# A change to a kernel

A Trainium2 kernel in Tile for eight cores. Each change is traced through the code before it is run; then its result is given, and at the end why.

## The inputs

From the reference program:

~~~python
D_MODEL = 1024
BATCH = 1
SEQ = 512
DEPTH = 1
FOX_HEADS = 8
FOX_HEAD_DIM = D_MODEL // 16
GLA_HEADS = 4
GLA_HEAD_K = D_MODEL // 16
GLA_HEAD_V = D_MODEL // 8
GLA_GATE_RANK = 16
GLA_GATE_TAU = 16.0
GLA_CHUNK = 64
Q_BLOCK = 128
FOX_W = FOX_HEADS * FOX_HEAD_DIM
GLA_KW = GLA_HEADS * GLA_HEAD_K
GLA_VW = GLA_HEADS * GLA_HEAD_V
D_MIX = FOX_W + GLA_VW
IN_SPLITS = (FOX_W, FOX_W, FOX_W, FOX_HEADS, GLA_KW, GLA_KW, GLA_VW, GLA_VW, GLA_GATE_RANK)
D_IN = FOX_W * 3 + FOX_HEADS + GLA_KW * 2 + GLA_VW * 2 + GLA_GATE_RANK
N_MEM = 256
MEM_HEADS = 4
MEM_HEAD_DIM = D_MODEL // MEM_HEADS
D_FF = 2816
MACARON_W = 0.5
RMS_EPS = 1e-6
kernel_name = "fox_gla_hymba_macaron_sandwich_layer"
_drawn_inputs = setup_float32
def setup_float32(seed: int = 0) -> dict:
    key = jax.random.key(0)
    ks = jax.random.split(key, 24)
    L = DEPTH
    return {
        "x": jax.random.normal(ks[0], (BATCH, SEQ, D_MODEL), jnp.float32),
        "mem": jax.random.normal(ks[1], (BATCH, N_MEM, D_MODEL), jnp.float32),
        "ffn1_g_pre": _gain(ks[2], (L, D_MODEL)),
        "ffn1_w_gu": _normal(ks[3], (L, D_MODEL, 2 * D_FF), D_MODEL ** -0.5),
        "ffn1_w_down": _normal(ks[4], (L, D_FF, D_MODEL), D_FF ** -0.5),
        "ffn1_g_post": _gain(ks[5], (L, D_MODEL)),
        "mix_g_pre": _gain(ks[6], (L, D_MODEL)),
        "mix_w_in": _normal(ks[7], (L, D_MODEL, D_IN), D_MODEL ** -0.5),
        "mix_w_a2": _normal(ks[8], (L, GLA_GATE_RANK, GLA_KW), GLA_GATE_RANK ** -0.5),
        "mix_b_a": _normal(ks[9], (L, GLA_KW), 0.1),
        "mix_b_f": _normal(ks[10], (L, FOX_HEADS), 0.1),
        "mix_g_gla": _gain(ks[11], (L, GLA_VW)),
        "mix_w_out": _normal(ks[12], (L, D_MIX, D_MODEL), D_MIX ** -0.5),
        "mix_g_post": _gain(ks[13], (L, D_MODEL)),
        "mem_g_pre": _gain(ks[14], (L, D_MODEL)),
        "mem_g_kv": _gain(ks[15], (L, D_MODEL)),
        "mem_w_q": _normal(ks[16], (L, D_MODEL, D_MODEL), D_MODEL ** -0.5),
        "mem_w_kv": _normal(ks[17], (L, D_MODEL, 2 * D_MODEL), D_MODEL ** -0.5),
        "mem_w_o": _normal(ks[18], (L, D_MODEL, D_MODEL), D_MODEL ** -0.5),
        "mem_g_post": _gain(ks[19], (L, D_MODEL)),
        "ffn2_g_pre": _gain(ks[20], (L, D_MODEL)),
        "ffn2_w_gu": _normal(ks[21], (L, D_MODEL, 2 * D_FF), D_MODEL ** -0.5),
        "ffn2_w_down": _normal(ks[22], (L, D_FF, D_MODEL), D_FF ** -0.5),
        "ffn2_g_post": _gain(ks[23], (L, D_MODEL)),
    }
def setup_float32(seed=0):
    import zlib
    import numpy as np
    out = dict(_drawn_inputs(seed))
    spreads = {}
    factors = {'ffn1_g_pre': 3.118,
     'ffn1_g_post': 4.366,
     'mix_b_a': 2.702,
     'mix_b_f': 4.321,
     'mix_g_gla': 5.984,
     'mix_g_post': 3.968,
     'mem_g_pre': 5.087,
     'mem_g_kv': 3.385,
     'mem_g_post': 17.116,
     'ffn2_g_pre': 31.357,
     'ffn2_g_post': 45.922}
    for name, (base, spread) in spreads.items():
        noise = np.random.default_rng([zlib.crc32(name.encode()), seed]).standard_normal(out[name].shape)
        drawn = base * np.exp(spread * noise) if base else spread * noise
        out[name] = __import__('jax').numpy.asarray(drawn.astype(out[name].dtype))
    for name, factor in factors.items():
        out[name] = (out[name] * factor).astype(out[name].dtype)
    return out
def setup_inputs():
    return {k: jnp.asarray(v).astype(jnp.bfloat16) for k, v in setup_float32(0).items()}
~~~

## The kernel

This version passes the check below.

~~~python
import numpy as np
import ml_dtypes
from concourse import mybir, bass
BF = mybir.dt.bfloat16
F32 = mybir.dt.float32
F16 = mybir.dt.float16
F32R = mybir.dt.float32r
ACT = mybir.ActivationFunctionType
ALU = mybir.AluOpType
EPS = 1e-6
G8 = [list(range(8))]
C4 = ("core_a", "core_b")
C8 = ("core_a", "core_b", "hbm")
def input_shard_spec():
    return {
        "x": (None, C8, None),
        "mix_w_a2": (None, None, C4),
        "mix_b_a": (None, C4),
        "mix_b_f": (None, C8),
    }
def consts():
    i = np.arange(128)
    cmask = np.where(i[None, :] > i[:, None], 1e30, 0.0).astype(ml_dtypes.bfloat16)
    same = (i[:, None] // 64) == (i[None, :] // 64)
    gmask = np.where(same & (i[:, None] <= i[None, :]), 1.0, 0.0).astype(ml_dtypes.bfloat16)
    pair = ((i[:, None] % 64) == (i[None, :] % 64)).astype(np.float32) / 1024.0
    return np.eye(128).astype(np.float16), np.concatenate([cmask, gmask], axis=1), pair
def kernel(tc, ins, outs):
    nc = tc.nc
    with (
        tc.sbuf_pool(name="sb", bufs=1) as sb,
        tc.psum_pool(name="ps", bufs=1) as ps,
        tc.manual_schedule(engines={mybir.EngineType.PE, mybir.EngineType.SP, mybir.EngineType.DVE, mybir.EngineType.Activation, mybir.EngineType.Pool}),
    ):
        build(tc, nc, ins, outs, sb, ps)
def build(tc, nc, ins, outs, sb, ps):
    V, S, P, T, SP = nc.vector, nc.scalar, nc.gpsimd, nc.tensor, nc.sync
    lo, hi = slice(0, 64), slice(64, 128)
    uid = [0]
    def nm(s):
        uid[0] += 1
        return f"{s}_{uid[0]}"
    def tl(shape, dt, name, tag=None):
        return sb.tile(shape, dt, name=name, tag=tag or name)
    def psb(b, shape=None, dt=F32):
        return ps.tile(shape or [128, 512], dt, name=nm("p"), tag=f"b{b}")
    def after(inst, dep):
        tc.add_manual_dep(inst.ins, dep.ins.name, mybir.DependencyInfo(mybir.DependencyClass.Sync, mybir.DependencyReason.DATA), reason="pace")
    hr = [tl([128, 8, 64], F16, f"hr{t}") for t in range(3)]
    ur = [tl([128, 8, 2, 64], F16, f"ur{j}") for j in range(4)]
    yr = [tl([128, 8, 256], F16, f"yr{j}") for j in range(2)]
    orc = tl([128, 8, 64], F16, "orc")
    kvr = tl([128, 8, 512], F16, "kvr")
    id_np, msk_np, pair_np = consts()
    id_d = nc.inline_tensor(id_np, name="idc")
    msk_d = nc.inline_tensor(msk_np, name="mskc")
    pair_d = nc.inline_tensor(pair_np, name="pairc")
    id16t = tl([128, 128], F16, "id16t")
    msk = tl([128, 256], BF, "msk")
    pairt = tl([128, 128], F32R, "pairt")
    id16, cmask, gmask, pair = id16t[:], msk[:, 0:128], msk[:, 128:256], pairt[:]
    mhalf = tl([128, 256], F32, "mhalf")
    V.memset(mhalf[:], -0.5)
    warm = tl([128, 1], F32, "warm")
    V.memset(warm[:], 0.0)
    def preload(func):
        S.activation(warm[:], warm[:], func)
    zer = tl([128, 512], BF, "zer")
    V.memset(zer[:], 0.0)
    def heat(n, b):
        d = psb(b)
        for _ in range(n):
            T.matmul(d[:], lhsT=zer[:, 0:128], rhs=zer[:], start=True, stop=True)
    heat(7, 6)
    x_d = ins["x"][0]
    xown = tl([128, 512], BF, "xown")
    for h in range(2):
        SP.dma_start(out=xown[h * 64:(h + 1) * 64, :], in_=x_d[:, h * 512:(h + 1) * 512])
    S.dma_start(out=id16t[:], in_=id_d[:])
    S.dma_start(out=pairt[:].bitcast(F32), in_=pair_d[:])
    g1row = tl([8, 128], BF, "g1row")
    S.dma_start(out=g1row[:], in_=ins["ffn1_g_pre"][0].rearrange("(k p) -> k p", p=128))
    preload(ACT.Silu)
    gnames = ["mix_g_pre", "mem_g_pre", "mem_g_kv", "ffn2_g_pre"]
    gi = {"mix": 0, "mem": 8, "kv": 16, "ffn2": 24, "gla": 32}
    gain_rows = tl([40, 128], BF, "gain_rows")
    V.memset(gain_rows[32:40, :], 0.0)
    def load_gu(name, dep=None):
        w = tl([128, 2, 8, 352], BF, name, "gu")
        src = ins[name][0].rearrange("(k p) (g n) -> p g k n", p=128, g=2)
        for g in range(2):
            for k in range(0, 8, 4):
                ld = SP.dma_start(out=w[:, g, k:k + 4], in_=src[:, g, k:k + 4, bass.ds(pid * 352, 352)])
                if dep is not None and g == k == 0:
                    after(ld, dep)
        return w
    def load_down(name, t):
        src = ins[name][0].rearrange("(R h) n -> h R n", R=8)
        m = 128 if t < 2 else 96
        w = tl([128, 8, 1024], BF, f"{name}{t}", f"dn{t}")
        return w, [(lambda a=a: SP.dma_start(out=w[0:m, a:a + 2, :], in_=src[t * 128:t * 128 + m, a:a + 2, :])) for a in range(0, 8, 2)]
    def load_gain_bc(name, tag):
        g = tl([128, 512], BF, name, tag)
        for h in range(2):
            SP.dma_start(out=g[h * 64:(h + 1) * 64, :], in_=ins[name][0:1, h * 512:(h + 1) * 512].broadcast_to([64, 512]))
        return g
    dn1, dn1_go = zip(*(load_down("ffn1_w_down", t) for t in range(3)))
    dn1_go = [g for t in dn1_go for g in t]
    dn1_go[0]()
    pid = SP.partition_id()
    head = pid // 2
    gu1 = load_gu("ffn1_w_gu")
    win_s = ins["mix_w_in"][0].rearrange("(k p) n -> p k n", p=128)
    wa = tl([128, 8, 128], BF, "wa")
    wb = tl([128, 8, 128], BF, "wb")
    wv = tl([128, 8, 128], BF, "wv")
    wz = tl([128, 8, 1], BF, "wz")
    wga = tl([128, 8, 16], BF, "wga")
    wd = tl([128, 8, 128], BF, "wd")
    wa2 = tl([16, 64], BF, "wa2")
    bfa = tl([128, 1], BF, "bfa")
    ones = tl([128, 64], F16, "ones")
    P.memset(ones[:], 1.0)
    at = tl([128, 4, 128], F16, "at")
    P.memset(at[:], 0.0)
    vz = tl([128, 4, 2, 64], F16, "vz")
    P.memset(vz[:], 0.0)
    reset = tl([128, 512], F32, "reset")
    P.memset(reset[:], 1.0)
    P.memset(reset[hi, :].rearrange("p (c t) -> p c t", c=8)[:, :, 0:1], 0.0)
    def gains(rows, n, name, b):
        gps = psb(b, [128, n], F32)
        T.matmul(gps[:], lhsT=rows[:], rhs=id16[0:n, 0:n], start=True, stop=True)
        g = tl([128, n], F32, name)
        V.tensor_copy(g[:], gps[:])
        return g
    def rsqrt(ssq, scale, eps, parts=slice(0, 128), w=1, tag=""):
        v = tl([128, w], F32, nm("rv"), f"rv{w}{tag}")
        r = tl([128, w], F32, nm("rr"), f"rr{w}{tag}")
        V.tensor_scalar(out=v[parts, :], in0=ssq, scalar1=scale, scalar2=eps, op0=ALU.mult, op1=ALU.add)
        P.tensor_tensor(out=r[parts, :], in0=v[parts, :], in1=mhalf[parts, 0:w], op=ALU.pow)
        return r
    def norm_T(ts, g, dst, banks, name):
        ssq = tl([128, 2], F32, nm("ssq"), name)
        for i, t in enumerate(ts):
            sq = tl([128, 1024], BF, nm("sq"), ["qd", "kd"][i])
            if i == 0:
                S.activation(sq[:], t[:], ACT.Square, accum_out=ssq[:, 0:1])
            else:
                V.tensor_tensor_reduce(out=sq[:], in0=t[:], in1=t[:], scale=1.0, scalar=0.0, op0=ALU.mult, op1=ALU.add, accum_out=ssq[:, 1:2])
        yield
        r = rsqrt(ssq[:], 1.0 / 1024, EPS, w=2, tag=name)
        yield
        drs = []
        for i in range(2):
            dr = tl([128, 128], F16, nm("dr"), f"dr{i}")
            V.tensor_scalar(out=dr[:], in0=id16, scalar1=r[:, i:i + 1], scalar2=None, op0=ALU.mult)
            drs.append(dr)
        yield
        pts = [psb(banks[b], [128, 2, 256]) for b in range(4)]
        for b in range(4):
            for kk in range(2):
                k = b * 2 + kk
                for i in range(2):
                    T.matmul(pts[b][:, kk, i * 128:(i + 1) * 128], lhsT=ts[i][:, k * 128:(k + 1) * 128], rhs=drs[i][:], start=True, stop=True)
        yield
        g, = g
        for b in range(4):
            if b % 2 == 0:
                V.tensor_tensor(out=dst[:, b * 2:b * 2 + 2, :], in0=pts[b][:], in1=g[:, b * 2:b * 2 + 2].unsqueeze(2).broadcast_to([128, 2, 256]), op=ALU.mult)
            else:
                for kk in range(2):
                    k = b * 2 + kk
                    S.activation(dst[:, k, :], pts[b][:, kk, :], ACT.Copy, scale=g[:, k:k + 1])
        yield
    g1T = tl([128, 8], F32, "g1T")
    st0 = tl([128, 2], F32R, "st0")
    sq0 = tl([128, 512], BF, "sq0", "junk")
    S.activation(sq0[:, 0:256], xown[:, 0:256], ACT.Square, accum_out=st0[:].bitcast(F32)[:, 0:1])
    V.tensor_tensor_reduce(out=sq0[:, 256:512], in0=xown[:, 256:512], in1=xown[:, 256:512], scale=1.0, scalar=0.0, op0=ALU.mult, op1=ALU.add, accum_out=st0[:].bitcast(F32)[:, 1:2])
    with tc.collective(
        replica_groups=G8,
        shared_outs=[t[:] for t in hr] + [u[:] for u in ur + yr] + [orc[:], kvr[:]],
        sems=22,
    ) as cc:
        sem = iter(cc.sems)
        def send(dst, src, **kw):
            s = next(sem)
            inc = cc.remote_dma_broadcast_einops(dst, src, remote_sem=s, **kw)
            cc.wait_inc(s, inc, acquire=[dst])
        KS = [0, 4, 1, 5, 2, 6, 3, 7]
        slot = {k: s for s, k in enumerate(KS)}
        def urv(k):
            s = slot[k]
            return ur[s // 2][:, :, s % 2, :]
        def ffn_gu(gu, extra={}):
            marks = []
            for t in range(3):
                m = 128 if t < 2 else 96
                pgu = [psb(2 * t), psb(2 * t + 1)]
                for ka, kb in [(0, 2), (2, 4), (4, 6), (6, 8)] if t == 0 else [(0, 8)]:
                    mms = []
                    for g in range(2):
                        for j, k in list(enumerate(KS))[ka:kb]:
                            mm = T.matmul(pgu[g][0:m, :], lhsT=gu[:, g, k, t * 128:t * 128 + m], rhs=urv(k), start=(j == 0), stop=(j == 7))
                        mms.append(mm)
                sg = tl([128, 512], F32, nm("sg"), "sg")
                hs = tl([128, 8, 64], F16, nm("hs"), f"hs{t}")
                S.activation(sg[0:m, :], pgu[0][0:m, :], ACT.Silu)
                hw = V.scalar_tensor_tensor(out=hs[0:m].rearrange("p s k -> p (s k)"), in0=pgu[1][0:m, :], scalar=1.0 / 64, in1=sg[0:m, :], op0=ALU.mult, op1=ALU.mult)
                send(hr[t][0:m], hs[0:m], rearrange="R p S k -> S p R k")
                marks.append((mms[0], mms[1], hw))
                if t in extra:
                    extra[t]()
            return marks
        def own_mm(halves, lhsT, rhs, first, last):
            for c in range(2):
                for h in range(2):
                    T.matmul(halves[c][h * 64:(h + 1) * 64, :], lhsT=lhsT, rhs=rhs[:, h * 512 + c * 256:h * 512 + c * 256 + 256], start=first, stop=last)
        def ffn_down(dn):
            f = [psb(6, [128, 256]), psb(7, [128, 256])]
            n = 0
            for t in range(3):
                m = 128 if t < 2 else 96
                for r in range(8):
                    own_mm(f, hr[t][0:m, r, :], dn[t][0:m, r, :], n == 0, n == 23)
                    n += 1
            return f
        def total(b, cols, w):
            tot = psb(b, [128, w])
            for i, c in enumerate(cols):
                T.matmul(tot[:], lhsT=pair, rhs=c, start=(i == 0), stop=(i == len(cols) - 1))
            return tot
        def power(src, eps, name):
            v = tl([128, 1], F32, nm(name), nm(name + "v"))
            V.tensor_scalar(out=v[:], in0=src, scalar1=eps, scalar2=None, op0=ALU.add)
            r = tl([128, 1], F32, nm(name), name)
            P.tensor_tensor(out=r[:], in0=v[:], in1=mhalf[:, 0:1], op=ALU.pow)
            return v, r
        def turn_send(h, r2, g, banks, gather):
            dr = tl([128, 128], F16, nm("dr"), "dr0")
            V.tensor_scalar(out=dr[:], in0=id16, scalar1=r2[:], scalar2=None, op0=ALU.mult)
            uT = tl([128, 8, 64], F16, nm("uT"), "uT")
            pts = []
            for c in range(4):
                pt = psb(banks[c], [128, 2, 64])
                T.matmul(pt[:].rearrange("p h t -> p (h t)"), lhsT=h[:, c * 128:(c + 1) * 128], rhs=dr[:], start=True, stop=True)
                pts.append(pt)
            last = None
            for c in range(4):
                last = V.tensor_tensor(
                    out=uT[:, 2 * c:2 * c + 2, :],
                    in0=pts[c][:],
                    in1=g.rearrange("p (h c) -> p c h", h=2)[:, c, :].unsqueeze(2).broadcast_to([128, 2, 64]),
                    op=ALU.mult,
                )
                if gather:
                    send(ur[c][:].rearrange("p r k t -> p r (k t)"), uT[:, 2 * c:2 * c + 2, :].rearrange("p k t -> p (k t)"), repeat="R p f -> S p R f")
            return uT, last
        def post_pre(f, res, ms, gpost, ff, tag, g, banks, gather=True, fill=None, heats=(2, 2, 2, 2), hb=5):
            st = tl([128, 4], F32R, nm("st"), "st")
            sf = st[:].bitcast(F32)
            fg = tl([128, 512], F32, nm("fg"), "ptmp")
            for c in range(2):
                junk = tl([128, 512], BF, nm("junk"), "junk")
                S.activation(junk[:, 0:256], f[c][:], ACT.Square, scale=2.0 if ff else 1.0, accum_out=sf[:, c:c + 1])
                o = slice(256 - c * 256, 512 - c * 256)
                V.tensor_tensor(out=fg[:, o], in0=f[1 - c][:], in1=gpost[:, o], op=ALU.mult)
            heat(heats[0], hb)
            tot = total(banks[0], [st[:, 0:1], st[:, 1:2]], 1)
            heat(heats[1], hb)
            junk = tl([128, 512], BF, nm("junk"), "junk")
            S.activation(junk[:], fg[:], ACT.Square, accum_out=sf[:, 2:3])
            junk2 = tl([128, 512], BF, nm("junk"), "junk2")
            V.tensor_tensor_reduce(out=junk2[:], in0=fg[:], in1=res[:], scale=2.0, scalar=0.0, op0=ALU.mult, op1=ALU.add, accum_out=sf[:, 3:4])
            _, r = power(tot[:], EPS / 1024 if ff else EPS, "r1")
            tot2 = total(banks[1], [st[:, 2:4]], 2)
            s2 = tl([128, 2], F32, nm("s2"), "s2")
            V.tensor_copy(s2[:], tot2[:])
            q1 = tl([128, 1], F32, nm("q1"), "q1")
            q2 = tl([128, 1], F32, nm("q2"))
            V.tensor_scalar(out=q1[:], in0=s2[:, 0:1], scalar1=r[:], scalar2=s2[:, 1:2], op0=ALU.mult, op1=ALU.add)
            V.tensor_scalar(out=q2[:], in0=q1[:], scalar1=r[:], scalar2=ms[:], op0=ALU.mult, op1=ALU.add)
            r2 = tl([128, 1], F32, nm("r2"), "r2")
            P.tensor_tensor(out=r2[:], in0=q2[:], in1=mhalf[:, 0:1], op=ALU.pow)
            h = tl([128, 512], F16, nm("h"), tag)
            V.scalar_tensor_tensor(out=h[:], in0=fg[:], scalar=r[:], in1=res[:], op0=ALU.mult, op1=ALU.add)
            heat(heats[2], hb)
            if fill is not None:
                fill()
            uT, last = turn_send(h, r2, g, banks[2:], gather)
            heat(heats[3], hb)
            return h, q2, uT, last
        wgaT = tl([16, 8, 128], BF, "wgaT", "tb")
        nbfa = tl([128, 1], F32, "nbfa")
        def fold():
            for j in range(2):
                gtp = psb(6 + j, [16, 4, 128])
                for k in range(4):
                    T.matmul(gtp[:, k, :], lhsT=wga[:, 4 * j + k, :], rhs=id16, start=True, stop=True)
                S.copy(wgaT[:, 4 * j:4 * j + 4, :], gtp[:])
        def fold_end():
            gep = psb(0, [128, 8, 64])
            for k in range(8):
                T.matmul(gep[:, k, :], lhsT=wgaT[:, k, :], rhs=wa2[:], start=True, stop=True)
            S.copy(wd[:, :, 64:128], gep[:])
            S.copy(wd[:, :, 0:64], wz[:].broadcast_to([128, 8, 64]))
            P.tensor_scalar(out=nbfa[:], in0=bfa[:], scalar1=-1.0, scalar2=None, op0=ALU.mult)
            preload(ACT.Softplus)
        gT = tl([128, 40], F32, "gT")
        def all_gains():
            gps = psb(7, [128, 40])
            T.matmul(gps[:], lhsT=gain_rows[:], rhs=id16[0:40, 0:40], start=True, stop=True)
            V.tensor_copy(gT[:], gps[:])
        tot0 = total(0, [st0[:, 0:1], st0[:, 1:2]], 1)
        gps = psb(1, [128, 8])
        T.matmul(gps[:], lhsT=g1row[:], rhs=id16[0:8, 0:8], start=True, stop=True)
        msx, rx = power(tot0[:], EPS, "r1")
        V.tensor_copy(g1T[:], gps[:])
        heat(3, 6)
        _, sent0 = turn_send(xown, rx, g1T[:], [2, 3, 4, 5], True)
        heat(5, 6)
        after(dn1_go[1](), sent0)
        for go in dn1_go[2:4]:
            go()
        SP.dma_start(out=wa2[:], in_=ins["mix_w_a2"][0])
        SP.dma_start(out=bfa[lo, :], in_=ins["mix_b_f"][0:1, 0:1].broadcast_to([64, 1]))
        SP.dma_start(out=bfa[hi, :], in_=ins["mix_b_a"][0].rearrange("(p o) -> p o", o=1))
        for j, n in enumerate(gnames):
            SP.dma_start(out=gain_rows[j * 8:(j + 1) * 8, :], in_=ins[n][0].rearrange("(k p) -> k p", p=128))
        SP.dma_start(out=gain_rows[32:40, 64:128], in_=ins["mix_g_gla"][0].rearrange("(k p) -> k p", p=64))
        marks = ffn_gu(gu1, {1: all_gains})
        gp_ffn1 = tl([128, 512], BF, "ffn1_g_post", "gpa")
        after(dn1_go[4](), marks[0][2])
        dn1_go[5]()
        after(dn1_go[6](), marks[1][0])
        after(dn1_go[7](), marks[1][2])
        for h in range(2):
            SP.dma_start(out=gp_ffn1[h * 64:(h + 1) * 64, :], in_=ins["ffn1_g_post"][0:1, h * 512:(h + 1) * 512].broadcast_to([64, 512]))
        dn1_go[8]()
        after(dn1_go[9](), marks[2][0])
        after(dn1_go[10](), marks[2][2])
        dn1_go[11]()
        SP.dma_start(out=wga[:], in_=win_s[:, :, 3080:3096])
        SP.dma_start(out=wz[:], in_=win_s[:, :, bass.ds(pid + 1536, 1)])
        for dst, off in (
            (wb[:, :, 0:64], pid * 64 + 512), (wb[:, :, 64:128], head * 64 + 1800),
            (wa[:, :, 0:64], pid * 64), (wa[:, :, 64:128], head * 64 + 1544),
        ):
            SP.dma_start(out=dst, in_=win_s[:, :, bass.ds(off, 64)])
        mt_ = [tl([128, 1024], BF, f"mt{i}", ["mt0", "mt1"][i]) for i in range(2)]
        for i in range(2):
            SP.dma_start(out=mt_[i][:], in_=ins["mem"][0, i * 128:(i + 1) * 128, :])
        f1 = ffn_down(dn1)
        h1, q1, u1T, sent1 = post_pre(f1, xown, msx, gp_ffn1, True, "h1", gT[:, 0:8], [0, 1, 2, 3, 4, 5], fill=fold)
        fold_end()
        heat(6, 5)
        memT = tl([128, 8, 256], F16, "memT")
        mn = norm_T(mt_, [gT[:, gi["kv"]:gi["kv"] + 8]], memT, [0, 1, 2, 5], "mssq")
        next(mn)
        next(mn)
        next(mn)
        wgr = tl([128, 8, 512], BF, "wgr", "wqb")
        wkv = tl([128, 8, 256], BF, "wkv")
        wkv_s = ins["mem_w_kv"][0].rearrange("(k p) (g n) -> p k g n", p=128, g=2)
        after(SP.dma_start(out=msk[:], in_=msk_d[:]), sent1)
        for dst, off in ((wv[:, :, 0:64], pid * 64 + 1024), (wv[:, :, 64:128], pid * 64 + 2056)):
            SP.dma_start(out=dst, in_=win_s[:, :, bass.ds(off, 64)])
        for k in range(0, 8, 4):
            SP.dma_start(out=wgr[:, k:k + 4, :], in_=win_s[:, k:k + 4, 2568:3080])
        for g in range(2):
            SP.dma_start(out=wkv[:, :, g * 128:(g + 1) * 128], in_=wkv_s[:, :, g, bass.ds(pid * 128, 128)])
        wout = tl([128, 8, 1024], BF, "wout", "wo")
        src = ins["mix_w_out"][0].rearrange("(g R p) n -> g p R n", g=2, p=64)
        for r in range(0, 8, 4):
            for g in range(2):
                SP.dma_start(out=wout[g * 64:(g + 1) * 64, r:r + 4, :], in_=src[g, :, r:r + 4, :])
        gp_mix = load_gain_bc("mix_g_post", "gpb")
        pz, pa, pb = psb(1), psb(2), psb(3)
        pv = psb(4, [128, 4, 128])
        for w, pp, ka, kb in ((wb, pb, 0, 4), (wd, pz, 0, 8), (wb, pb, 4, 8), (wa, pa, 0, 8)):
            for j, k in list(enumerate(KS))[ka:kb]:
                T.matmul(pp[:], lhsT=w[:, k, :], rhs=urv(k), start=(j == 0), stop=(j == 7))
        def v_proj(i):
            for j, k in enumerate(KS):
                for b in range(2):
                    T.matmul(pv[b * 64:(b + 1) * 64, i, :], lhsT=ur[slot[k] // 2][:, 2 * i + b, slot[k] % 2, :], rhs=wv[:, k, :], start=(j == 0), stop=(j == 7))
        v_proj(0)
        v_proj(1)
        sp = tl([128, 512], F32, "sp", "ta")
        cs = tl([128, 512], F32, "cs")
        S.activation(sp[:], pz[:], ACT.Softplus, bias=nbfa[:], scale=-1.0)
        preload(ACT.Exp)
        V.tensor_tensor_scan(out=cs[:], data0=reset[:], data1=sp[:], initial=0.0, op0=ALU.mult, op1=ALU.subtract)
        cbc = tl([128, 512], F32, "cbc")
        V.tensor_copy(cbc[lo, :], cs[lo, :])
        P.tensor_copy(cbc[hi, :], cs[lo, :])
        fq = tl([64, 512], F16, "fq")
        fk = tl([64, 512], F16, "fk")
        S.activation(fk[:], pb[lo, :], ACT.Copy)
        eb = tl([128, 512], F32, "eb", "sg")
        enb = tl([128, 512], F32, "enb", "tb")
        S.activation(enb[hi, :], cs[hi, :], ACT.Exp, scale=-1.0 / 16)
        S.activation(eb[hi, :], cs[hi, :], ACT.Exp, scale=1.0 / 16)
        S.activation(fq[:], pa[lo, :], ACT.Copy, scale=-0.125)
        qd = tl([128, 512], F32, "qd")
        kd = tl([128, 512], F32, "kd")
        qh = tl([128, 512], F16, "qh", "hs0")
        ke = tl([128, 512], F16, "ke", "hs2")
        dsc = tl([128, 64, 8], F32, "dsc")
        vv = tl([128, 4, 128], F16, "vv")
        V.tensor_tensor(out=kd[hi, :], in0=pb[hi, :], in1=enb[hi, :], op=ALU.mult)
        V.scalar_tensor_tensor(out=qd[hi, :], in0=pa[hi, :], scalar=0.125, in1=eb[hi, :], op0=ALU.mult, op1=ALU.mult)
        dec = eb[hi, :].rearrange("p (c t) -> p c t", c=8)[:, :, 63:64]
        P.tensor_tensor(out=ke[hi, :].rearrange("p (c t) -> p c t", c=8), in0=kd[hi, :].rearrange("p (c t) -> p c t", c=8), in1=dec.broadcast_to([64, 8, 64]), op=ALU.mult)
        P.tensor_copy(dsc[hi], eb[hi, :].rearrange("p (c t) -> p t c", c=8)[:, 63:64, :].broadcast_to([64, 64, 8]))
        P.memset(dsc[hi, :, 0:1], 0.0)
        P.tensor_copy(qh[hi, :], qd[hi, :])
        scs = []
        for i in range(4):
            n = (i + 1) * 128
            sc = psb([0, 6, 7, 1][i])
            scs.append(sc)
            T.matmul(sc[:, 0:n], lhsT=fq[:, i * 128:n], rhs=fk[:, 0:n], start=True, stop=False)
            T.matmul(sc[:, i * 128:n], lhsT=id16, rhs=cmask, start=False, stop=True)
        v_proj(2)
        v_proj(3)
        pkt = psb(3, [128, 4, 64], F16)
        for i in range(4):
            T.transpose(pkt[:, i, :], ke[hi, i * 128:(i + 1) * 128], id16[hi, hi])
        pat = psb(5, [128, 4, 64])
        for i in range(4):
            for b in range(2):
                c = slice((2 * i + b) * 64, (2 * i + b) * 64 + 64)
                T.matmul(pat[b * 64:(b + 1) * 64, i, :], lhsT=kd[hi, c], rhs=qd[hi, c], start=True, stop=True)
        prs, dgs, lss = [], [], []
        def softmax(i):
            n = (i + 1) * 128
            ss = tl([128, 512], F32, nm("ss"), f"ss{i % 2}")
            mx = tl([128, 1], F32, nm("mx"), f"mx{i}")
            V.tensor_tensor_reduce(out=ss[:, 0:n], in0=scs[i][:, 0:n], in1=cbc[:, 0:n], scale=1.0, scalar=3e38, op0=ALU.add, op1=ALU.min, accum_out=mx[:])
            pr = tl([128, 512], F16, nm("pr"), ["pr0", "pr1", "pr2", "hs1"][i])
            ls = tl([128, 1], F32, nm("ls"), f"ls{i}")
            S.activation(pr[:, 0:n], ss[:, 0:n], ACT.Exp, bias=mx[:], scale=-1.0, accum_out=ls[:])
            prs.append(pr)
            lss.append(ls)
        def recip(i):
            dg = tl([128, 128], F16, nm("dg"), f"dg{i}")
            rl = tl([128, 1], F32, nm("rl"), f"rl_{i}")
            V.reciprocal(rl[:], lss[i][:])
            V.tensor_scalar(out=dg[:], in0=id16, scalar1=rl[:], scalar2=None, op0=ALU.mult)
            dgs.append(dg)
        pts = [None] * 4
        def turn(i):
            pT = psb([2, 6, 7, 1][i])
            for j in range(i + 1):
                T.matmul(pT[:, j * 128:(j + 1) * 128], lhsT=prs[i][:, j * 128:(j + 1) * 128], rhs=dgs[i][:], start=True, stop=True)
            pts[i] = (pT, tl([128, 512], F16, nm("pTs"), ["pTs0", "pTs1", "junk", "junk2"][i]))
        def turned(i):
            pT, o = pts[i]
            n = (i + 1) * 128
            S.copy(o[:, 0:n], pT[:, 0:n])
        ken = tl([128, 4, 64], F16, "ken")
        softmax(0)
        softmax(1)
        softmax(2)
        S.copy(vv[:], pv[:])
        recip(0)
        softmax(3)
        recip(1)
        V.tensor_copy(ken[:], pkt[:])
        recip(2)
        for b in range(2):
            P.tensor_copy(vz[b * 64:(b + 1) * 64, :, b, :], vv[b * 64:(b + 1) * 64, :, 64:128])
        recip(3)
        turn(0)
        turn(1)
        psc = psb(0, [128, 64, 8])
        for i in range(4):
            T.matmul(psc[hi, :, 2 * i:2 * i + 2].rearrange("p v b -> p b v"), lhsT=ken[:, i, :], rhs=vz[:, i, :, :], start=True, stop=True)
        turn(2)
        turn(3)
        turned(0)
        turned(1)
        turned(2)
        turned(3)
        for b in range(2):
            V.tensor_tensor(out=at[b * 64:(b + 1) * 64, :, b * 64:(b + 1) * 64], in0=pat[b * 64:(b + 1) * 64], in1=gmask[b * 64:(b + 1) * 64, b * 64:(b + 1) * 64].unsqueeze(1).broadcast_to([64, 4, 64]), op=ALU.mult)
        stt = tl([128, 64, 8], F16, "stt")
        V.tensor_tensor_scan(out=stt[hi].rearrange("p v c -> p (v c)"), data0=dsc[hi].rearrange("p v c -> p (v c)"), data1=psc[hi].rearrange("p v c -> p (v c)"), initial=0.0, op0=ALU.mult, op1=ALU.add)
        pxo = psb(4)
        def fox_pv(i):
            n = (i + 1) * 128
            for j in range(i + 1):
                T.matmul(pxo[lo, i * 128:n], lhsT=vv[:, j, 0:64], rhs=pts[i][1][:, j * 128:(j + 1) * 128], start=(j == 0), stop=(j == i))
        g1 = tl([128, 512], F32, "g1", "ta")
        g2 = tl([128, 512], F32, "g2", "tb")
        gate = tl([128, 8, 64], F32, "gate")
        def gr_proj(half, b):
            grp = psb(b, [128, 4, 64])
            for r in range(4):
                for j, k in enumerate(KS):
                    c = (half * 4 + r) * 64
                    T.matmul(grp[hi, r, :], lhsT=wgr[:, k, c:c + 64], rhs=u1T[:, slot[k], :], start=(j == 0), stop=(j == 7))
            return grp
        def gr_gate(half, grp):
            grf = grp[hi].rearrange("p r t -> p (r t)")
            c = slice(half * 256, half * 256 + 256)
            S.activation(g1[hi, c], grf, ACT.Tanh, scale=0.5)
            V.scalar_tensor_tensor(out=g2[hi, c], in0=g1[hi, c], scalar=1.0, in1=grf, op0=ALU.add, op1=ALU.mult)
            rr = slice(half * 4, half * 4 + 4)
            P.tensor_tensor(out=gate[hi, rr], in0=g2[hi, c].rearrange("p (r t) -> p r t", r=4), in1=gT[hi, gi["gla"] + half * 4:gi["gla"] + half * 4 + 4].unsqueeze(2).broadcast_to([64, 4, 64]), op=ALU.mult)
        gr0 = gr_proj(0, 3)
        oT = tl([128, 512], F16, "oT")
        fox_pv(0)
        fox_pv(1)
        fox_pv(2)
        fox_pv(3)
        pgo = psb(7)
        for i in range(4):
            T.matmul(pgo[hi, i * 128:(i + 1) * 128], lhsT=vv[:, i, 64:128], rhs=at[:, i, :], start=(i == 0), stop=False)
        for c in range(1, 8):
            T.matmul(pgo[hi, c * 64:(c + 1) * 64], lhsT=stt[hi, :, c - 1], rhs=qh[hi, c * 64:(c + 1) * 64], start=False, stop=(c == 7))
        next(mn)
        gr1 = gr_proj(1, 6)
        S.copy(oT[lo, :], pxo[lo, :])
        osent = V.tensor_copy(oT[hi, :], pgo[hi, :])
        send(orc[:], oT[:].rearrange("p (s k) -> p s k", s=8), rearrange="R p S k -> S p R k")
        gr_gate(0, gr0)
        gr_gate(1, gr1)
        next(mn)
        wq_ = [tl([128, 4, 1024], BF, f"wq{i}", ["wqa", "wqb"][i]) for i in range(2)]
        wq_s = ins["mem_w_q"][0].rearrange("(k p) n -> p k n", p=128)
        for k in range(0, 8, 2):
            ld = SP.dma_start(out=wq_[k // 4][:, k % 4:k % 4 + 2, :], in_=wq_s[:, k:k + 2, :])
            if k == 0:
                after(ld, osent)
        kvp = psb(0)
        kvs = tl([128, 512], F16, "kvs")
        for k in range(8):
            T.matmul(kvp[:, 0:256], lhsT=wkv[:, k, 0:128], rhs=memT[:, k, :], start=(k == 0), stop=(k == 7))
        osq = tl([128, 8, 64], F16, "osq", "fq")
        S.activation(osq[hi], orc[hi], ACT.Square)
        pn = psb(1, [128, 2])
        for h in range(4):
            for j in range(2):
                T.matmul(pn[(h % 2) * 64:(h % 2) * 64 + 64, h // 2:h // 2 + 1], lhsT=osq[hi, 2 * h + j, :], rhs=ones[hi, 0:1], start=(j == 0), stop=(j == 1))
        for i in range(2):
            for k in range(8):
                T.matmul(kvp[:, 256 + i * 128:384 + i * 128], lhsT=memT[:, k, i * 128:(i + 1) * 128], rhs=wkv[:, k, 128:256], start=(k == 0), stop=(k == 7))
        kv_inst = S.copy(kvs[:], kvp[:])
        send(kvr[:], kvs[:], repeat="R p f -> S p R f")
        og = tl([128, 8, 64], F32, "og", "ta")
        V.tensor_tensor(out=og[hi], in0=orc[hi], in1=gate[hi], op=ALU.mult)
        rg = rsqrt(pn[:], 4.0 / 128, 4.0 * EPS, w=2)
        dh = tl([128, 2, 128], F16, "dh")
        V.tensor_tensor(out=dh[:], in0=id16.unsqueeze(1).broadcast_to([128, 2, 128]), in1=rg[:].unsqueeze(2).broadcast_to([128, 2, 128]), op=ALU.mult)
        pr_ = psb(2, [128, 4, 64])
        T.matmul(pr_[hi].rearrange("p h t -> p (h t)"), lhsT=ones[:], rhs=dh[:].rearrange("p h t -> p (h t)"), start=True, stop=True)
        heat(2, 7)
        for i in range(2):
            V.tensor_tensor(
                out=orc[hi, 4 * i:4 * i + 4].rearrange("p (h j) t -> p h j t", j=2),
                in0=og[hi, 4 * i:4 * i + 4].rearrange("p (h j) t -> p h j t", j=2),
                in1=pr_[hi, 2 * i:2 * i + 2].unsqueeze(2).broadcast_to([64, 2, 2, 64]),
                op=ALU.mult,
            )
        mp = [psb(4, [128, 256]), psb(5, [128, 256])]
        for r in range(8):
            own_mm(mp, orc[:, r, :], wout[:, r, :], r == 0, r == 7)
        h2, q2, u2T, _ = post_pre(mp, h1, q1, gp_mix, False, "h2", gT[:, gi["mem"]:gi["mem"] + 8], [1, 2, 3, 6, 7, 1], False, hb=0)
        gu2 = load_gu("ffn2_w_gu", kv_inst)
        wo = tl([128, 8, 1024], BF, "wo", "wo")
        wo_s = ins["mem_w_o"][0].rearrange("(k p) n -> p k n", p=128)
        for k in range(0, 8, 2):
            SP.dma_start(out=wo[:, k:k + 2, :], in_=wo_s[:, k:k + 2, :])
        gp_mem = load_gain_bc("mem_g_post", "gpa")
        gp_ffn2 = load_gain_bc("ffn2_g_post", "gpb")
        dn2, dn2_go = zip(*(load_down("ffn2_w_down", t) for t in range(3)))
        dn2_go = [g for t in dn2_go for g in t]
        for go in dn2_go[:4]:
            go()
        qm = tl([128, 8, 64], F16, "qm", "pTs1")
        for hh in range(2):
            pq = psb(4 + hh, [128, 4, 64])
            for m in range(4):
                for j, k in enumerate(KS):
                    T.matmul(pq[:, m, :], lhsT=wq_[k // 4][:, k % 4, (hh * 4 + m) * 128:(hh * 4 + m + 1) * 128], rhs=u2T[:, slot[k], :], start=(j == 0), stop=(j == 7))
            V.tensor_scalar(out=qm[:, hh * 4:hh * 4 + 4], in0=pq[:], scalar1=1.0 / 16, scalar2=None, op0=ALU.mult)
        nmx = tl([128, 2], F32, "mem_nmx")
        pe = tl([128, 2, 256], F16, "mem_p", "pr0")
        lm = tl([128, 2], F32, "mem_l")
        PT = tl([128, 2, 2, 128], F16, "PT", "pr1")
        om = tl([128, 8, 64], F16, "om", "pTs0")
        pSs = []
        for hh in range(2):
            pS = psb(6 + hh, [128, 256])
            pSs.append(pS)
            for k in range(2):
                for par in range(2):
                    R = (hh * 2 + par) * 2 + k
                    T.matmul(pS[par * 64:(par + 1) * 64, :], lhsT=qm[:, R, :], rhs=kvr[:, R, 0:256], start=(k == 0), stop=(k == 1))
        for hh in range(2):
            V.tensor_reduce(out=nmx[:, hh:hh + 1], in_=pSs[hh][:], axis=mybir.AxisListType.X, op=ALU.max, negate=True)
            S.activation(pe[:, hh, :], pSs[hh][:], ACT.Exp, bias=nmx[:, hh:hh + 1], accum_out=lm[:, hh:hh + 1])
        heat(3, 3)
        mdg = []
        rm = tl([128, 2], F32, "mem_r")
        for hh in range(2):
            V.reciprocal(rm[:, hh:hh + 1], lm[:, hh:hh + 1])
            mdg.append(tl([128, 128], F16, nm("dg"), f"dg{hh}"))
            V.tensor_scalar(out=mdg[hh][:], in0=id16, scalar1=rm[:, hh:hh + 1], scalar2=None, op0=ALU.mult)
        for hh in range(2):
            pPT = psb(hh, [128, 2, 128])
            for i in range(2):
                T.matmul(pPT[:, i, :], lhsT=pe[:, hh, i * 128:(i + 1) * 128], rhs=mdg[hh][:], start=True, stop=True)
            if hh == 0:
                heat(1, 3)
            (V.tensor_copy if hh == 0 else S.copy)(PT[:, hh], pPT[:])
        for hh in range(2):
            pO = psb(4 + hh, [128, 4, 64])
            for rr in range(4):
                R = hh * 4 + rr
                for i in range(2):
                    T.matmul(pO[:, rr, :], lhsT=kvr[:, R, 256 + i * 128:384 + i * 128], rhs=PT[:, hh, i, (rr // 2) * 64:(rr // 2) * 64 + 64], start=(i == 0), stop=(i == 1))
            (V.tensor_copy if hh == 0 else S.copy)(om[:, hh * 4:hh * 4 + 4], pO[:])
        cp = [psb(3, [128, 256]), psb(2, [128, 256])]
        for k in range(8):
            own_mm(cp, om[:, k, :], wo[:, k, :], k == 0, k == 7)
        h3, _, _, sent3 = post_pre(cp, h2, q2, gp_mem, False, "h1", gT[:, gi["ffn2"]:gi["ffn2"] + 8], [0, 1, 4, 5, 6, 7], fill=lambda: preload(ACT.Silu), hb=7)
        heat(6, 7)
        for i, go in enumerate(dn2_go[4:]):
            ld = go()
            if i == 0:
                after(ld, sent3)
        ffn_gu(gu2)
        f2 = ffn_down(dn2)
        st = tl([128, 4], F32R, "stl", "st")
        sf = st[:].bitcast(F32)
        fg = tl([128, 512], F32, "fgl", "ptmp")
        for c in range(2):
            junk = tl([128, 512], BF, nm("junk"), "junk")
            S.activation(junk[:, 0:256], f2[c][:], ACT.Square, scale=2.0, accum_out=sf[:, c:c + 1])
            o = slice(256 - c * 256, 512 - c * 256)
            V.tensor_tensor(out=fg[:, o], in0=f2[1 - c][:], in1=gp_ffn2[:, o], op=ALU.mult)
        heat(2, 1)
        tot = total(0, [st[:, 0:1], st[:, 1:2]], 1)
        _, r = power(tot[:], EPS / 1024, "r1")
        ov = outs[0][0].rearrange("(r t) (h c n) -> h c t r n", r=8, h=2, c=2)
        y = tl([128, 512], BF, "y")
        for c in range(2):
            V.scalar_tensor_tensor(out=y[:, c * 256:c * 256 + 256], in0=fg[:, c * 256:c * 256 + 256], scalar=r[:], in1=h3[:, c * 256:c * 256 + 256], op0=ALU.mult, op1=ALU.add)
            send(yr[c][:], y[:, c * 256:c * 256 + 256].bitcast(F16), repeat="R p f -> S p R f")
        for c in range(2):
            for h in range(2):
                (SP if h == 0 else S).dma_start(out=ov[h, c], in_=yr[c][h * 64:(h + 1) * 64].bitcast(BF))
~~~

## The check

Each version is built for the chip and then run in the instruction-level simulator with its race detector on. The run must end, and the outputs must be finite and agree with the reference within bounds. A version can fail by a data race, a semaphore race, a deadlock, NaN or inf, wrong values, a read of memory that it has not written, or a refusal by the build. The simulator fills memory that was never written with NaN and refuses most reads of bytes that still belong to an earlier tile. Tile gives a tile its slot at its first write; tiles of one tag take their slots in the order in which the code first writes them, while other ready work may be reordered; a deadlock over slots is found when the kernel is built.

## Change 1, to the kernel above

~~~diff
--- before.py
+++ after.py
@@ -257,7 +257,7 @@
                 if gather:
                     send(ur[c][:].rearrange("p r k t -> p r (k t)"), uT[:, 2 * c:2 * c + 2, :].rearrange("p k t -> p (k t)"), repeat="R p f -> S p R f")
             return uT, last
-        def post_pre(f, res, ms, gpost, ff, tag, g, banks, gather=True, fill=None, heats=(2, 2, 2, 2), hb=5):
+        def post_pre(f, res, ms, gpost, ff, tag, g, banks, gather=True, fill0=None, fill=None, heats=(2, 1, 2, 2), hb=5):
             st = tl([128, 4], F32R, nm("st"), "st")
             sf = st[:].bitcast(F32)
             fg = tl([128, 512], F32, nm("fg"), "ptmp")
@@ -266,6 +266,8 @@
                 S.activation(junk[:, 0:256], f[c][:], ACT.Square, scale=2.0 if ff else 1.0, accum_out=sf[:, c:c + 1])
                 o = slice(256 - c * 256, 512 - c * 256)
                 V.tensor_tensor(out=fg[:, o], in0=f[1 - c][:], in1=gpost[:, o], op=ALU.mult)
+            if fill0 is not None:
+                fill0()
             heat(heats[0], hb)
             tot = total(banks[0], [st[:, 0:1], st[:, 1:2]], 1)
             heat(heats[1], hb)
@@ -275,6 +277,8 @@
             V.tensor_tensor_reduce(out=junk2[:], in0=fg[:], in1=res[:], scale=2.0, scalar=0.0, op0=ALU.mult, op1=ALU.add, accum_out=sf[:, 3:4])
             _, r = power(tot[:], EPS / 1024 if ff else EPS, "r1")
             tot2 = total(banks[1], [st[:, 2:4]], 2)
+            if fill is not None:
+                fill()
             s2 = tl([128, 2], F32, nm("s2"), "s2")
             V.tensor_copy(s2[:], tot2[:])
             q1 = tl([128, 1], F32, nm("q1"), "q1")
@@ -286,26 +290,25 @@
             h = tl([128, 512], F16, nm("h"), tag)
             V.scalar_tensor_tensor(out=h[:], in0=fg[:], scalar=r[:], in1=res[:], op0=ALU.mult, op1=ALU.add)
             heat(heats[2], hb)
-            if fill is not None:
-                fill()
             uT, last = turn_send(h, r2, g, banks[2:], gather)
             heat(heats[3], hb)
             return h, q2, uT, last
         wgaT = tl([16, 8, 128], BF, "wgaT", "tb")
         nbfa = tl([128, 1], F32, "nbfa")
+        gtps = []
         def fold():
             for j in range(2):
-                gtp = psb(6 + j, [16, 4, 128])
+                gtps.append(psb(2 + j, [16, 4, 128]))
                 for k in range(4):
-                    T.matmul(gtp[:, k, :], lhsT=wga[:, 4 * j + k, :], rhs=id16, start=True, stop=True)
-                S.copy(wgaT[:, 4 * j:4 * j + 4, :], gtp[:])
+                    T.matmul(gtps[j][:, k, :], lhsT=wga[:, 4 * j + k, :], rhs=id16, start=True, stop=True)
         def fold_end():
-            gep = psb(0, [128, 8, 64])
+            for j in range(2):
+                S.copy(wgaT[:, 4 * j:4 * j + 4, :], gtps[j][:])
+            gep = psb(6, [128, 8, 64])
             for k in range(8):
                 T.matmul(gep[:, k, :], lhsT=wgaT[:, k, :], rhs=wa2[:], start=True, stop=True)
             S.copy(wd[:, :, 64:128], gep[:])
             S.copy(wd[:, :, 0:64], wz[:].broadcast_to([128, 8, 64]))
-            P.tensor_scalar(out=nbfa[:], in0=bfa[:], scalar1=-1.0, scalar2=None, op0=ALU.mult)
             preload(ACT.Softplus)
         gT = tl([128, 40], F32, "gT")
         def all_gains():
@@ -321,23 +324,21 @@
         _, sent0 = turn_send(xown, rx, g1T[:], [2, 3, 4, 5], True)
         heat(5, 6)
         after(dn1_go[1](), sent0)
-        for go in dn1_go[2:4]:
+        for go in dn1_go[2:6]:
             go()
+        marks = ffn_gu(gu1, {2: all_gains})
+        gp_ffn1 = tl([128, 512], BF, "ffn1_g_post", "gpa")
+        after(dn1_go[6](), marks[0][2])
+        after(dn1_go[7](), marks[1][0])
         SP.dma_start(out=wa2[:], in_=ins["mix_w_a2"][0])
         SP.dma_start(out=bfa[lo, :], in_=ins["mix_b_f"][0:1, 0:1].broadcast_to([64, 1]))
         SP.dma_start(out=bfa[hi, :], in_=ins["mix_b_a"][0].rearrange("(p o) -> p o", o=1))
         for j, n in enumerate(gnames):
             SP.dma_start(out=gain_rows[j * 8:(j + 1) * 8, :], in_=ins[n][0].rearrange("(k p) -> k p", p=128))
         SP.dma_start(out=gain_rows[32:40, 64:128], in_=ins["mix_g_gla"][0].rearrange("(k p) -> k p", p=64))
-        marks = ffn_gu(gu1, {1: all_gains})
-        gp_ffn1 = tl([128, 512], BF, "ffn1_g_post", "gpa")
-        after(dn1_go[4](), marks[0][2])
-        dn1_go[5]()
-        after(dn1_go[6](), marks[1][0])
-        after(dn1_go[7](), marks[1][2])
         for h in range(2):
             SP.dma_start(out=gp_ffn1[h * 64:(h + 1) * 64, :], in_=ins["ffn1_g_post"][0:1, h * 512:(h + 1) * 512].broadcast_to([64, 512]))
-        dn1_go[8]()
+        after(dn1_go[8](), marks[1][2])
         after(dn1_go[9](), marks[2][0])
         after(dn1_go[10](), marks[2][2])
         dn1_go[11]()
@@ -352,8 +353,8 @@
         for i in range(2):
             SP.dma_start(out=mt_[i][:], in_=ins["mem"][0, i * 128:(i + 1) * 128, :])
         f1 = ffn_down(dn1)
-        h1, q1, u1T, sent1 = post_pre(f1, xown, msx, gp_ffn1, True, "h1", gT[:, 0:8], [0, 1, 2, 3, 4, 5], fill=fold)
-        fold_end()
+        h1, q1, u1T, sent1 = post_pre(f1, xown, msx, gp_ffn1, True, "h1", gT[:, 0:8], [0, 1, 2, 3, 4, 5], fill0=fold, fill=fold_end, heats=(1, 0, 2, 2))
+        P.tensor_scalar(out=nbfa[:], in0=bfa[:], scalar1=-1.0, scalar2=None, op0=ALU.mult)
         heat(6, 5)
         memT = tl([128, 8, 256], F16, "memT")
         mn = norm_T(mt_, [gT[:, gi["kv"]:gi["kv"] + 8]], memT, [0, 1, 2, 5], "mssq")
~~~

### Trace

1. Hunks in order.
   - `post_pre` signature: new `fill0`; the default `heats` goes from (2,2,2,2) to (2,1,2,2).
   - `fill0()` is called after the two `fg` products and before `heat(heats[0], hb)`.
   - `fill()` moves from just before `turn_send` to just after `tot2 = total(banks[1], ...)`.
   - `fold` writes PSUM banks 2 and 3 (was 6 and 7), and its two `S.copy` into `wgaT` (tag `tb`) move into `fold_end`. `gep` moves from bank 0 to 6. The `nbfa` instruction leaves `fold_end`.
   - `dn1_go[2:6]` are issued before `ffn_gu`. `all_gains` is called at `t == 2` instead of 1. The loads of `wa2`, `bfa` and `gain_rows` now stand after `ffn_gu`, and the paces on `dn1_go[4..8]` change.
   - The first `post_pre` call gets `fill0=fold, fill=fold_end, heats=(1, 0, 2, 2)`; `nbfa` is computed after it.

2. `fill0=fold`, banks 2 and 3. `gtps.append(psb(2 + j, [16, 4, 128]))` takes 4*128*4 = 2048 bytes, one bank each. Earlier users of these banks are `pgu` of t = 1, read by the Silu and the `scalar_tensor_tensor` before `ffn_down`. The next user is `turn_send` with `banks[2:]` = [2, 3, 4, 5], so its `pt` for c = 0 and 1 takes banks 2 and 3. Is `gtps` read before that? `fold_end` runs at `fill()`, ahead of `turn_send`, and `S.copy(wgaT[:, 4 * j:4 * j + 4, :], gtps[j][:])` is the last read. The slot order is old `pgu`, `gtps`, `pt`, with no cycle.

3. `gep` in bank 6. That bank holds `f[0]` of the first `post_pre`. Its readers are the Square for c = 0 and the product for c = 1, which reads `f[1 - c]` = `f[0]`. Both stand before `fill0()`. The `gep` matmuls come after `tot2`, so the release precedes them. `gep` is 8*64*4 = 2048 bytes, one bank.

4. `heat(0, 5)`: `psb(5)` is made and the loop runs zero times, so the tile has no write. A slot is taken at the first write, so this tile takes none and blocks nobody. `heat(1, 5)` writes one matmul into bank 5, whose previous holder `pgu[1]` of t = 2 has been read by then.

5. Operands of the fold. `wga` and `wz` are loaded before `f1 = ffn_down(dn1)` in code order, and `wa2` and `bfa` now load after `ffn_gu` but before `post_pre`. `fold`, `fold_end` and the later `P.tensor_scalar(out=nbfa[:], ...)` all follow those writes. `nbfa` is first read by the Softplus, well after. GpSimd touches only SBUF there. These close.

6. `wgaT`, tag `tb`: its first write is now in `fold_end`; the next tiles of that tag are `enb` and `g2`, both written later. Its last read, the `gep` matmul, precedes `enb`. Closed.

7. The third `post_pre` passes `fill=lambda: preload(ACT.Silu)`, which moves earlier on the ScalarE queue, after both Square uses. `turn_send` uses no ScalarE activation, so nothing needs the old place. The second call passes no fill, and the smaller `heats` default drops only scratch matmuls.

8. SP queue and paces. Loads `dn1_go[2:6]` write `dn1` tiles, each with its own tag and no earlier holder. `after(dn1_go[6](), marks[0][2])` and `after(dn1_go[7](), marks[1][0])` wait for work that needs `gu1` and `ur`, both ahead of these loads. No cycle appears.

9. `all_gains` at t = 2. Bank 7 there: `pgu` uses banks 4 and 5 for t = 2, so 7 is free until `f[1]`. The PSUM side closes. The operand is next: `T.matmul(gps[:], lhsT=gain_rows[:], rhs=id16[0:40, 0:40], ...)` reads all 40 rows of `gain_rows`.

10. Who writes `gain_rows` before that read? At the top, `V.memset(gain_rows[32:40, :], 0.0)` writes rows 32 to 39. Rows 0 to 31 come only from `SP.dma_start(out=gain_rows[j * 8:(j + 1) * 8, :], ...)` for j = 0..3: rows 0-7, 8-15, 16-23, 24-31. Before the change these loads preceded `marks = ffn_gu(...)`. Now they follow it. Inside `ffn_gu` the line `if t in extra: extra[t]()` traces `all_gains` on the last trip, t = 2, before the function returns, so before any of the four loads has been traced.

11. Could dependency tracking still put the loads first? Dependencies are taken from access history in the order of the code: the matmul, traced first, depends on the memset alone, and the four loads become write-after-read successors of the matmul. They must therefore wait for it. No `after` line names the `all_gains` matmul, and no second call rebuilds `gT`. So the order is forced the wrong way on every schedule rather than left to a race.

12. What the read returns. `gain_rows` has its own tag and no earlier holder is printed; rows 0 to 31 were never written, so the simulator holds NaN there. The matmul contracts over these 32 partitions, multiplying by `id16`, and NaN times zero is NaN, so every column of `gps` is affected. Separately, columns 64:128 of rows 32 to 39 would be the memset zeros, so the `gla` gains would be missing too. `gT[:, 0:8]` then feeds `turn_send` in the first `post_pre`, and the NaN reaches `u1T` and everything after.

13. Weighing. Bank reuse, tags, `nbfa` and the paces hold. The fault met first, on every schedule, is the PE read of `gain_rows[0:32]` with no earlier write in the code. A data race is unlikely, since the loads are ordered after the read. The forecast is a read of never-written memory; the NaN it spreads is the consequence, and a report under that name is the nearest alternative.

Verdict before the run: it reads memory that it has not written, or goes out of bounds (chance of passing: 3 in 100).

### Result

The version read memory that it had not written, or went out of bounds.

~~~text
concourse.bass_interp.WorkerFailure: Worker process crashed during simulation: 1 (exit code 1), 2 (exit code 1), 3 (exit code 1), 4 (exit code 1), 5 (exit code 1), 6 (exit code 1), 7 (exit code 1), 8 (exit code 1)
Worker 1 raised RuntimeError: Attempt to read data for sbuf tensor gain_rows_138 (id: 25) accessed memory that's partially uninitialized
(The other workers' errors are in this exception's `raised`, and on stderr.)
~~~

## Trying a fix

Steps 10 to 12 found it: the unwritten part of worker 1's `gain_rows_138` is rows 0 to 31. The `all_gains` call must follow the five `gain_rows` loads. Moving the call, rather than the loads, keeps them deferred, and its PE place after t = 2.

~~~diff
--- before.py
+++ after.py
@@ -327,5 +327,5 @@
         for go in dn1_go[2:6]:
             go()
-        marks = ffn_gu(gu1, {2: all_gains})
+        marks = ffn_gu(gu1)
         gp_ffn1 = tl([128, 512], BF, "ffn1_g_post", "gpa")
         after(dn1_go[6](), marks[0][2])
@@ -337,4 +337,5 @@
             SP.dma_start(out=gain_rows[j * 8:(j + 1) * 8, :], in_=ins[n][0].rearrange("(k p) -> k p", p=128))
         SP.dma_start(out=gain_rows[32:40, 64:128], in_=ins["mix_g_gla"][0].rearrange("(k p) -> k p", p=64))
+        all_gains()
         for h in range(2):
             SP.dma_start(out=gp_ffn1[h * 64:(h + 1) * 64, :], in_=ins["ffn1_g_post"][0:1, h * 512:(h + 1) * 512].broadcast_to([64, 512]))
~~~

The matmul now reads `gain_rows` after all its writers in code order, so it waits for the loads and the `gla` columns are also complete. PE gains a wait on SP's loads; SP's paces ahead of those loads name only earlier t = 0 and t = 1 work, so no cycle forms. Bank 7 is free until `f[1]`. The remaining risk is a second fault in the moved fold, which the stopped simulation never reached; its banks and operands trace clean. Chance of passing: 90 in 100.

The patched version was refused by the build.

~~~text
[INTERNAL_ERROR] [NCC_INLA001] Unhandled exception with message: === BIR verification failed ===
Reason: Instruction output is consumed by FP32r matmult I-180 but is not rounded to FP32r
Instruction: I-172
Opcode: ISA
Instruction Source: (ISA: I-172)Source Kernel "test_kernel:timed_kernel"File "kernel.py",line 180
~~~

### A second try, on top of the first

The run ends in a build refusal, so it neither refutes the first cause nor tests its patch; a different complaint now shows. Line 180 of `kernel.py`, counted back from the diff's line 257, is the `V.tensor_tensor_reduce` whose `accum_out=st0[:].bitcast(F32)[:, 1:2]` stores plain fp32: instruction I-172. I-180 is likely the `tot0` matmul in `total`, which reads `st0` as `F32R`. Neither patch touches these lines, and the message does not say why the passing kernel escaped. A repair must make writer and reader agree. `post_pre` and the tail also write statistics through F32 views, and `pairt` is loaded so; all are read in `total`. Reading both operands there as F32 mends every place, without asking the accumulator output to round.

~~~diff
--- before.py
+++ after.py
@@ -230,5 +230,5 @@
             tot = psb(b, [128, w])
             for i, c in enumerate(cols):
-                T.matmul(tot[:], lhsT=pair, rhs=c, start=(i == 0), stop=(i == len(cols) - 1))
+                T.matmul(tot[:], lhsT=pair.bitcast(F32), rhs=c.bitcast(F32), start=(i == 0), stop=(i == len(cols) - 1))
             return tot
         def power(src, eps, name):
~~~

Every `F32R` matmul goes through `total`, so none remains for the refusal to name. The views have the same width, bytes and tiles, so dependencies, banks and space stay, and the sums lose no precision. The new risk is a build rule on fp32 matmuls or on these views. The moved gains call and the fold have still not been shown to finish in the simulator, and the unexplained escape of the passing kernel leaves doubt. Chance of passing: 77 in 100.

The patched version passed the check.

The check passed, so both refusals are gone: the gains call now follows its loads and the statistics matmuls read F32, which cures the fault and keeps the change; no chip run was made. The second edit gives up `F32R` in these matmuls; declaring the tiles F32 instead was not tried. Why the passing kernel escaped the refusal stays open. The first forecast's "only" omits `after(dn1_go[1](), sent0)`, which is earlier still. The first edit alone was refused by the build, and the second was not run alone.

## Why change 1 failed

The deciding rule is that a read must follow its writer in code, because Tile takes dependencies from the order of accesses. It rests on Tile's access history and the first message. In the kernel before the change, the loads stood before `ffn_gu`, which protected the same matmul.

The second refusal has its own rule, stated by the build for I-172: an accumulator output that an FP32r matmul consumes must be rounded to FP32r by the instruction that writes it. Plain fp32 bits stored by such an output and read through an `F32R` operand break it. Reading them as F32 takes the matmul out of the rule. The same writer and reader stand in the kernel that passed, so no line of change 1 is shown to have caused this refusal.

A chip would be harmed by the first fault (not run): the ordered read would take leftover SBUF bytes as gains, and, if those bytes are finite, rows 32 to 39 would give zeros for `mix_g_gla`, since its load also came after.

The trace in hindsight. The verdict before the run was right. Steps 9 to 11 decided it, and they hold. In step 12 the memset zeros are those of `gain_rows`; had the read been allowed, NaN times zero would reach the `gla` columns of `gps` as well, so there they would be NaN, not zeros.

Step 7 is wrong that `preload(ACT.Silu)` moves earlier on the ScalarE queue. It is traced earlier, but no ScalarE instruction stands between its new place and its old one, so its place in that queue is the same. This does not touch the verdict.

The result settles the doubt of step 13: the read itself is refused, before any NaN in an output is reported. The patched version passes with `fill0=fold, fill=fold_end`, the banks of `fold` and `gep` and the `heats` of change 1 as they were, which supports the bank, tag and pace checks of steps 2 to 8.

The trace did not weigh the FP32r rule, and the first try gave 90 in 100 without it. That refusal names a line that neither change 1 nor the first patch had touched.

To carry over. When loads are moved past a call that takes callbacks, expand the call and check that every row the callback reads is written by an earlier line. Tile orders a later-traced load after the read, so it cannot rescue it. Check also whether a tile read as `F32R` is written as plain fp32 through a bitcast: the build can refuse it, though it let the same lines pass in the kernel before the change, so unchanged lines can be the ones refused.
